# Transformer block with attention, gated linear recurrence and a Strassen feed-forward layer

A Trainium2 kernel in Tile, and a series of changes to it. Each change is traced through the code, then its result is given.

The ramp loop runs over the sixteen 128-row chunks of the model dimension: `ada_block` forms the modulation on VectorE and TensorE, `make_h` writes the normalised, transposed activations as hi/lo pairs in `acts`, and `q_part`, `v_part` and `kv_part` project them. The projections before the feed-forward layer use `mm3`, three matmuls on split operands that accumulate in PSUM, with weights streamed by `load_w` through the three-slot `stage` pool. Attention and a gated recurrence follow, partly as generator chains that `bg.tick()` interleaves with the projections, and their outputs are merged through DRAM buffers. The feed-forward layer runs Strassen-like products numbered 1 to 7 over eleven hidden groups, accumulating several products in one bank chain, then a down projection in two parts. Tile orders conflicting accesses through data dependencies and slot releases, so bank and slot counts decide which tiles may be live together.

## The inputs

The reference program's inputs, by name, type and shape:

~~~text
x: float32 [1, 512, 2048]
c: float32 [1, 2048]
positions: int32 [1, 512]
w_ada: float32 [1, 2048, 12288]
b_ada: float32 [1, 12288]
g_pre_mix: float32 [1, 2048]
g_post_mix: float32 [1, 2048]
g_pre_ffn: float32 [1, 2048]
g_post_ffn: float32 [1, 2048]
w_in: float32 [1, 2048, 9472]
attn_sinks: float32 [1, 16]
w_attn_proj: float32 [1, 1024, 2048]
hg_lower_bounds: float32 [2, 1024]
hg_norm: float32 [1, 128]
w_hgrn_proj: float32 [1, 1024, 2048]
w_out: float32 [1, 2048, 2048]
w_ffn_in: float32 [1, 2048, 11264]
w_ffn_out: float32 [1, 5632, 2048]
~~~

## The kernel

This version passes the check below. Parts that the changes do not touch are left out, as marked.

~~~python
import math
from contextlib import ExitStack
import concourse.bass as bass
import concourse.tile as tile
from concourse import mybir
from concourse._compat import with_exitstack
F32 = mybir.dt.float32
F32R = mybir.dt.float32r
I32 = mybir.dt.int32
AF = mybir.ActivationFunctionType
ALU = mybir.AluOpType
AX = mybir.AxisListType
P = 128
S = 512
NTB = S // P
D = 2048
KC = D // P
HID = 5632
HC = HID // P
HG = 8
EPS = 1e-6
LEVELS = (32, 16, 8, 4, 2, 1, 64)
GRP = 4
NGRP = HC // GRP
DVE_KC = 4
MAGIC = 12582912.0
TWO_PI = 2.0 * math.pi
C1 = 6.28125
C2 = 0.0019350051879882812
C3 = TWO_PI - C1 - C2
PI_DOWN = 3.1415925
FIRST = {"ident": P, "ones": P, "c": KC, "gpre": 2 * KC, "bada": 2 * KC}
REST = {"amask": 256, "hmask": 6 * 32, "sink": 16, "lb": 2 * HG, "hgain": 1, "invf": 8}
class _Background:
    def __init__(self):
        self.waiting, self.live, self.now, self.width = [], [], 0, 2
    def add(self, chain):
        task = [chain, 0]
        self.waiting.append(task)
        return task
    def _step(self, task):
        try:
            task[1] = self.now + (next(task[0]) or 1)
        except StopIteration:
            self.live.remove(task)
            task[0] = None
    def tick(self):
        self.now += 1
        while self.waiting and len(self.live) < self.width:
            task = self.waiting.pop(0)
            task[1] = self.now
            self.live.append(task)
        for task in self.live:
            if task[1] <= self.now:
                self._step(task)
                return
    def finish(self, tasks=None):
        while (self.live or self.waiting) if tasks is None else any(t[0] is not None for t in tasks):
            self.tick()
@with_exitstack
def kernel_body(
# ... lines 62 to 72 left out
    w_kv: bass.AP,
    w_ih: bass.AP,
    w_hg: bass.AP,
    w_gate: bass.AP,
# ... lines 77 to 82 left out
):
# ... lines 84 to 86 left out
    PSUM = bass.MemoryType.PSUM
    const = ctx.enter_context(tc.tile_pool(name="const", bufs=1))
    actx = ExitStack()
    actp = actx.enter_context(tc.tile_pool(name="actp", bufs=1))
    staging = ExitStack()
    stage = staging.enter_context(tc.tile_pool(name="stage", bufs=3))
    dram = ctx.enter_context(tc.tile_pool(name="dram", bufs=1, space=bass.MemoryType.DRAM))
    banks = ExitStack()
    psum = {
        "acc": banks.enter_context(tc.tile_pool(name="psa", bufs=5, space=PSUM)),
        "bg": banks.enter_context(tc.tile_pool(name="psb", bufs=3, space=PSUM)),
    }
    def acc_bank():
        return psum["acc"].tile([P, 512], F32, name="acc", tag="acc")
    def bg_bank():
        return psum["bg"].tile([P, 512], F32, name="bg", tag="bg" if psum["bg"] is not psum["acc"] else "acc")
    ahead = [20]
    def load_w(ap, width=1024):
        with tc.high_priority(offset=ahead[0]):
            raw = stage.tile([P, 1024], F32, name="wraw", tag="wraw")
            hi = stage.tile([P, 1024], F32R, name="whi", tag="whi")
            lo = stage.tile([P, 1024], F32R, name="wlo", tag="wlo")
            nc.sync.dma_start(raw[:, :width], ap)
            nc.scalar.copy(out=hi[:, :width], in_=raw[:, :width])
            nc.vector.tensor_tensor(
                out=lo[:, :width], in0=raw[:, :width], in1=hi[:, :width].bitcast(F32), op=ALU.subtract
            )
        return hi, lo
    def split(hi, lo, src):
        nc.scalar.copy(out=hi, in_=src)
        nc.vector.tensor_tensor(out=lo, in0=src, in1=hi.bitcast(F32), op=ALU.subtract)
    def mm3(pt, a, b, first, last):
        (ahi, alo), (bhi, blo) = a, b
        nc.tensor.matmul(pt, lhsT=ahi, rhs=bhi, start=first, stop=False)
        nc.tensor.matmul(pt, lhsT=ahi, rhs=blo, start=False, stop=False)
        nc.tensor.matmul(pt, lhsT=alo, rhs=bhi, start=False, stop=last)
    def tblock(wap, idx, xs, tok=slice(0, S)):
        pt = acc_bank()[:, tok]
        nk = len(xs)
        for half in range(nk // 8):
            whi, wlo = load_w(wap[idx * (nk // 8) + half])
            for j in range(8):
                k = half * 8 + j
                cs = slice(j * P, (j + 1) * P)
                mm3(pt, (whi[:, cs], wlo[:, cs]), (xs[k][0][:, tok], xs[k][1][:, tok]), k == 0, k == nk - 1)
                if j % 2:
                    bg.tick()
        return pt
# ... lines 135 to 149 left out
    apair = [(actp.tile([P, 2, S], F32R, name=f"ahi{k}"), actp.tile([P, 2, S], F32R, name=f"alo{k}")) for k in range(KC // 2)]
    acts = [(apair[k // 2][0][:, k % 2], apair[k // 2][1][:, k % 2]) for k in range(KC)]
    right = ExitStack()
    vp = right.enter_context(tc.tile_pool(name="vp", bufs=1, side="right"))
    first = const.tile([P, sum(FIRST.values())], F32, name="first")
    rest = vp.tile([P, sum(REST.values())], F32, name="rest")
    pos_i = vp.tile([P, NTB], I32, name="pos_i")
# ... lines 157 to 170 left out
    ab = const.tile([P, 2, 2, KC], F32, name="ab")
    def rstd(ss, n, width, pool):
        r = pool.tile([P, width], F32, name="rstd", tag="rstd", bufs=2)
        nc.vector.tensor_scalar(out=r, in0=ss, scalar1=1.0 / n, scalar2=EPS, op0=ALU.mult, op1=ALU.add)
        nc.scalar.activation(out=r, in_=r, func=AF.Sqrt)
        nc.vector.reciprocal(out=r, in_=r)
        return r
    lb = const.tile([P, HG], F32, name="lb")
    oml = const.tile([P, HG], F32, name="oml")
    cos_t = const.tile([P, NTB, 8], F32, name="cos_t")
    sin_t = const.tile([P, NTB, 8], F32, name="sin_t")
    def prep_tables(pool):
        mx = pool.tile([P, HG], F32, name="lbm")
        e = pool.tile([P, 2, HG], F32, name="lbe")
        nc.vector.tensor_tensor(out=mx, in0=lbr[:, 0], in1=lbr[:, 1], op=ALU.max)
        for i in range(2):
            nc.vector.tensor_tensor(out=e[:, i], in0=lbr[:, i], in1=mx, op=ALU.subtract)
        nc.scalar.activation(out=e, in_=e, func=AF.Exp)
        nc.vector.tensor_tensor(out=mx, in0=e[:, 0], in1=e[:, 1], op=ALU.add)
        nc.vector.reciprocal(out=mx, in_=mx)
        nc.vector.tensor_tensor(out=lb, in0=e[:, 0], in1=mx, op=ALU.mult)
        nc.vector.tensor_scalar(out=oml, in0=lb, scalar1=-1.0, scalar2=1.0, op0=ALU.mult, op1=ALU.add)
        pf = pool.tile([P, NTB], F32, name="posf")
        ang = pool.tile([P, NTB, 8], F32, name="ang")
        n = pool.tile([P, NTB, 8], F32, name="angn")
        nc.vector.tensor_copy(pf, pos_i)
        for tb in range(NTB):
            nc.vector.tensor_scalar(out=ang[:, tb], in0=invf, scalar1=pf[:, tb:tb + 1], scalar2=None, op0=ALU.mult)
        for m in (4096.0, 1.0):
            nc.vector.tensor_scalar(out=n, in0=ang, scalar1=1.0 / (m * TWO_PI), scalar2=MAGIC,
                                    op0=ALU.mult, op1=ALU.add)
            nc.vector.tensor_scalar(out=n, in0=n, scalar1=MAGIC, scalar2=None, op0=ALU.subtract)
            for cc in (C1, C2, C3):
                nc.vector.scalar_tensor_tensor(out=ang, in0=n, scalar=-m * cc, in1=ang,
                                               op0=ALU.mult, op1=ALU.add)
        nc.vector.tensor_scalar(out=ang, in0=ang, scalar1=PI_DOWN, scalar2=-PI_DOWN, op0=ALU.min, op1=ALU.max)
        nc.scalar.activation(out=sin_t, in_=ang, func=AF.Sin)
        nc.scalar.activation(out=n, in_=ang, func=AF.Sin, scale=0.5)
        nc.vector.tensor_tensor(out=n, in0=n, in1=n, op=ALU.mult)
        nc.vector.tensor_scalar(out=cos_t, in0=n, scalar1=-2.0, scalar2=1.0, op0=ALU.mult, op1=ALU.add)
    def ada_acc(pool, tiles, kcs, width, bias_row, bufs):
        acc = pool.tile([P, 512], F32, name="adaacc", tag="adaacc", bufs=2)
# ... lines 213 to 215 left out
        for ap in tiles:
            t = pool.tile([P, 2048], F32, name="ada", tag="ada", bufs=bufs)
# ... lines 218 to 223 left out
        return acc
    hT = acts
    q0_banks = [acc_bank() for _ in range(NTB)]
    v_half = [vp.tile([P, NTB, 512], F32, name=f"v{i}") for i in range(2)]
    left = ExitStack()
    kvp = left.enter_context(tc.tile_pool(name="kvp", bufs=1))
    kv = [kvp.tile([P, 512], F32, name=f"kv{i}") for i in range(2)]
    with tc.tile_pool(name="ramp", bufs=1, reuse_waits="tile") as rp:
        xt = rp.tile([P, NTB, D], F32, name="xt")
        ss = rp.tile([P, NTB], F32, name="ss")
# ... lines 234 to 237 left out
        c_pad = rp.tile([P, KC, 32], F32, name="c_pad")
# ... lines 239 to 241 left out
        for tb in range(NTB):
            nc.scalar.activation(out=v_half[1].rearrange("p n v -> p (n v)"), in_=xt[:, tb], func=AF.Square, accum_out=ss[:, tb:tb + 1])
            r = rstd(ss[:, tb:tb + 1], D, 1, rp)
            nc.vector.tensor_scalar(out=xt[:, tb], in0=xt[:, tb], scalar1=r, scalar2=None, op0=ALU.mult)
        weights = {}
        def ada_block(k):
            pm = bg_bank()
            part = rp.tile([P, 256], F32, name="part", tag="part", bufs=2)
            for t in range(2):
                wt = rp.tile([P, 2048], F32, name="ada", tag="ada", bufs=4)
                nc.sync.dma_start(wt, ada_r[2 * k + t])
                for j in range(8):
                    kc, g = 8 * t + j, j % 4
                    w = wt[:, j * 256:(j + 1) * 256]
                    if kc == 0:
                        nc.vector.tensor_scalar(out=part, in0=w, scalar1=c_sb[:, 0:1], scalar2=None, op0=ALU.mult)
                    elif kc < DVE_KC:
                        nc.vector.scalar_tensor_tensor(out=part, in0=w, scalar=c_sb[:, kc:kc + 1], in1=part,
                                                       op0=ALU.mult, op1=ALU.add)
                    else:
                        nc.tensor.matmul(pm[32 * g:32 * g + 32, 0:256], lhsT=c_pad[:, kc], rhs=w,
                                         start=(kc < DVE_KC + 4), stop=(kc >= 12), tile_position=(0, 32 * g))
            nc.vector.tensor_tensor(out=part, in0=part, in1=pm[:, 0:256], op=ALU.add)
            return pm, part
        def make_h(k, pm, part):
            for i in range(2):
                nc.tensor.matmul(pm[:, 256 + i:257 + i], lhsT=part[:, i * P:(i + 1) * P], rhs=ones[:, 0:1], start=True, stop=True)
            pt = bg_bank()
            for tb in range(NTB):
                nc.tensor.transpose(pt[:, tb * P:(tb + 1) * P], xt[:, tb, k * P:(k + 1) * P], ident)
            nc.vector.tensor_scalar(out=ab[:, 0, 0, k:k + 1], in0=pm[:, 256:257], scalar1=bada1[:, 0, k:k + 1],
                                    scalar2=gpre[:, 0, k:k + 1], op0=ALU.add, op1=ALU.mult)
            nc.vector.tensor_tensor(out=ab[:, 0, 1, k:k + 1], in0=pm[:, 257:258], in1=bada1[:, 1, k:k + 1], op=ALU.add)
            h = rp.tile([P, S], F32, name="h", tag="h", bufs=2)
            nc.scalar.activation(out=h, in_=pt, func=AF.Identity, scale=ab[:, 0, 0, k:k + 1], bias=ab[:, 0, 1, k:k + 1])
            split(acts[k][0], acts[k][1], h)
        def q_part(k):
            if k % 2 == 0:
                weights["q"] = load_w(w_qa[k // 2])
            qhi, qlo = weights["q"]
            cs = slice((k % 2) * 512, (k % 2) * 512 + 512)
            for tb in range(NTB):
                ts_ = slice(tb * P, (tb + 1) * P)
                mm3(q0_banks[tb], (acts[k][0][:, ts_], acts[k][1][:, ts_]), (qhi[:, cs], qlo[:, cs]), k == 0, k == KC - 1)
        def v_part(k):
            vhi, vlo = load_w(w_ih[k // 2])
            for tb in range(NTB):
                ts_ = slice(tb * P, (tb + 1) * P)
                pv = acc_bank() if tb % 2 == 0 else bg_bank()
                for j in range(2):
                    xh = acts[k - 1 + j]
                    cs = slice(j * 512, j * 512 + 512)
                    mm3(pv, (xh[0][:, ts_], xh[1][:, ts_]), (vhi[:, cs], vlo[:, cs]), j == 0, j == 1)
                dst = v_half[0][:, tb]
                if k == 1:
                    nc.vector.tensor_copy(dst, pv)
                else:
                    nc.vector.tensor_tensor(out=dst, in0=dst, in1=pv, op=ALU.add)
        def kv_part(t):
            whi, wlo = load_w(w_kv[t])
            for half in range(2):
                pk = acc_bank() if half == 0 else bg_bank()
                for i in range(2):
                    tb = 2 * half + i
                    ts_ = slice(tb * P, (tb + 1) * P)
                    for j in range(4):
                        xh = acts[4 * t + j]
                        cs = slice(j * 256, j * 256 + 256)
                        mm3(pk[:, i * 256:i * 256 + 256], (xh[0][:, ts_], xh[1][:, ts_]), (whi[:, cs], wlo[:, cs]),
                            i == 0 and j == 0, i == 1 and j == 3)
                if t == 0:
                    nc.vector.tensor_copy(kv[half], pk)
                else:
                    nc.vector.tensor_tensor(out=kv[half], in0=kv[half], in1=pk, op=ALU.add)
        for k in range(KC + 1):
            if k < KC:
                pm, part = ada_block(k)
            if k > 0:
                q_part(k - 1)
            if k < KC:
                make_h(k, pm, part)
            if k > 0 and k % 2 == 0:
                v_part(k - 1)
            if k > 0 and k % 4 == 0:
                kv_part(k // 4 - 1)
            if k == 4:
                prep_tables(rp)
    ahead[0] = 120
    o_dram = dram.tile([HG, P, S], F32, name="o_dram")
    hp = right.enter_context(tc.tile_pool(name="hgw", bufs=1, side="right"))
    def project(hd):
        pq = tblock(w_hg, hd * 3, hT)
        q = hp.tile([P, S], F32, name="q", tag="q", bufs=4)
        nc.scalar.activation(out=q, in_=pq, func=AF.Sigmoid)
        nc.vector.tensor_tensor(out=q, in0=q, in1=pq, op=ALU.mult)
        pf = tblock(w_hg, hd * 3 + 1, hT)
        f = hp.tile([P, S], F32, name="f", tag="f")
        nc.scalar.activation(out=f, in_=pf, func=AF.Sigmoid)
        nc.vector.tensor_scalar(out=f, in0=f, scalar1=oml[:, hd:hd + 1], scalar2=lb[:, hd:hd + 1],
                                op0=ALU.mult, op1=ALU.add)
        key = hp.tile([P, S], F32, name="key", tag="key", bufs=4)
        nc.vector.tensor_scalar(out=key, in0=f, scalar1=-1.0, scalar2=1.0, op0=ALU.mult, op1=ALU.add)
        nc.scalar.activation(out=f, in_=f, func=AF.Ln)
        b = hp.tile([P, S], F32, name="b", tag="b", bufs=4)
        for tb in range(NTB):
            ts_ = slice(tb * P, (tb + 1) * P)
            nc.vector.tensor_tensor_scan(out=b[:, ts_], data0=ones, data1=f[:, ts_], initial=0.0, op0=ALU.mult, op1=ALU.add)
        return q, key, b
    gates = {}
    def project_g(hd):
        pg = tblock(w_hg, hd * 3 + 2, hT)
        gates[hd] = hp.tile([P, S], F32, name="sg", tag="sg", bufs=3)
        nc.scalar.activation(out=gates[hd], in_=pg, func=AF.Sigmoid)
    def recur(hd, q, key, b):
        bc = b.rearrange("p (n t) -> p n t", t=P)
        vh = v_half[hd // 4][:, :, (hd % 4) * P:(hd % 4 + 1) * P]
        kd = xp.tile([P, 3, P], F32, name="kd", tag="kd", bufs=2)
        nc.vector.tensor_tensor(out=kd, in0=bc[:, 0:3, P - 1:P].broadcast_to([P, 3, P]), in1=bc[:, 0:3], op=ALU.subtract)
        nc.scalar.activation(out=kd, in_=kd, func=AF.Exp)
        nc.vector.tensor_tensor(out=kd, in0=kd, in1=key.rearrange("p (n t) -> p n t", t=P)[:, 0:3], op=ALU.mult)
        qe = xp.tile([P, S], F32, name="qe", tag="qe", bufs=2)
        nc.scalar.activation(out=qe, in_=b, func=AF.Exp)
        ebl = xp.tile([P, NTB], F32, name="ebl", tag="ebl", bufs=2)
        nc.vector.tensor_copy(ebl, qe.rearrange("p (n t) -> p n t", t=P)[:, :, P - 1])
        nc.vector.tensor_tensor(out=qe, in0=qe, in1=q, op=ALU.mult)
        X = xp.tile([P, 7, S], F32, name="X", tag="X", bufs=2)
        for li, m in enumerate(LEVELS):
# ... lines 369 to 373 left out
            nc.vector.tensor_tensor(out=xv[:, :, 1], in0=bv[:, :, 1], in1=ref, op=ALU.subtract)
        nc.scalar.activation(out=X, in_=X, func=AF.Exp)
        yield 7 if hd else 10
        pk = bg_bank()
        for tb in range(3):
            nc.tensor.transpose(pk[:, tb * P:(tb + 1) * P], kd[:, tb], ident)
        kdn = xp.tile([P, 3, P], F32, name="kdn", tag="kdn", bufs=2)
        nc.scalar.copy(out=kdn, in_=pk[:, 0:384].rearrange("p (n t) -> p n t", t=P))
        for li, m in enumerate(LEVELS):
            xv = X[:, li].rearrange("p (n a m) -> p n a m", a=2, m=m)
# ... lines 384 to 391 left out
        st = xp.tile([P, 3, P], F32, name="st", tag="st", bufs=2)
        nc.scalar.copy(out=st[:, 0], in_=pu[:, 0:P])
        for tb in (1, 2):
            nc.vector.scalar_tensor_tensor(out=st[:, tb], in0=st[:, tb - 1], scalar=ebl[:, tb:tb + 1],
# ... lines 396 to 398 left out
        for tb in range(NTB):
# ... lines 400 to 412 left out
            pm = xp.tile([P, 6, 32], F32, name="pm", tag="tmp", bufs=2)
# ... lines 414 to 425 left out
        ss = xp.tile([P, NTB], F32, name="hss", tag="hss", bufs=2)
        on = xp.tile([P, NTB, P], F32, name="hon", tag="hon", bufs=2)
# ... lines 428 to 439 left out
        oT = xp.tile([P, S], F32, name="oT", tag="tmp", bufs=2)
# ... lines 441 to 443 left out
    a_dram = dram.tile([8, P, S], F32, name="a_dram")
    def rope(pool, t, tb, nh):
        cs = cos_t[:, tb].unsqueeze(1).broadcast_to([P, nh, 8])
        sn = sin_t[:, tb].unsqueeze(1).broadcast_to([P, nh, 8])
        tmp = pool.tile([P, 4, 8, 8], F32, name="ropet", tag="ropet", bufs=1)
        t1, t2 = t[:, :, 0:8], t[:, :, 8:16]
        nc.vector.tensor_tensor(out=tmp[:, 0, :nh], in0=t1, in1=cs, op=ALU.mult)
        nc.vector.tensor_tensor(out=tmp[:, 1, :nh], in0=t2, in1=sn, op=ALU.mult)
        nc.vector.tensor_tensor(out=tmp[:, 2, :nh], in0=t2, in1=cs, op=ALU.mult)
        nc.vector.tensor_tensor(out=tmp[:, 3, :nh], in0=t1, in1=sn, op=ALU.mult)
        nc.vector.tensor_tensor(out=t1, in0=tmp[:, 0, :nh], in1=tmp[:, 1, :nh], op=ALU.subtract)
        nc.vector.tensor_tensor(out=t2, in0=tmp[:, 2, :nh], in1=tmp[:, 3, :nh], op=ALU.add)
    with tc.tile_pool(name="attw", bufs=1, reuse_waits="tile") as ap_:
        kT = ap_.tile([P, 4, S], F32R, name="kT")
        def prep_k(tb):
            src = kv[tb // 2][:, (tb % 2) * 256:(tb % 2) * 256 + 256]
            kn = ap_.tile([P, 2, 64], F32, name="kn", tag="kn", bufs=2)
            nc.scalar.copy(out=kn, in_=src[:, 0:P].rearrange("p (g d) -> p g d", g=2))
            rope(ap_, kn, tb, 2)
            ks = ap_.tile([P, 2, 2, 2, 64], F32R, name="ks", tag="qT", bufs=3)
# ... lines 464 to 473 left out
        def evac_q(tb, pt):
            qn = ap_.tile([P, 8, 64], F32, name="qn", tag="qn", bufs=4)
            nc.scalar.mul(qn, pt.rearrange("p (h d) -> p h d", h=8), 0.125)
            rope(ap_, qn, tb, 8)
            return qn
        def attend4(g, tb, half, qn):
            h0 = g * 8 + half * 4
            qs = ap_.tile([P, 4, 2, 64], F32R, name="qs", tag="qs", bufs=3)
            split(qs[:, :, 0], qs[:, :, 1], qn[:, half * 4:half * 4 + 4])
            yield 3
            qT = ap_.tile([P, 4, P], F32R, name="qT", tag="qT", bufs=3)
# ... lines 485 to 490 left out
            sb = ap_.tile([P, 4, 256], F32, name="sc", tag="sc", bufs=3)
            m, negm, den, es = (ap_.tile([P, 4], F32, name=nm, tag=nm, bufs=3) for nm in ("m", "negm", "den", "es"))
# ... lines 493 to 517 left out
            for kb in range(k0 // P, 2):
# ... lines 519 to 521 left out
                pT = ap_.tile([P, 512], F32, name="pT", tag="pT", bufs=3)
# ... lines 523 to 531 left out
            at = ap_.tile([P, 2, P], F32, name="at", tag="at", bufs=1)
            nc.scalar.copy(out=at, in_=po[:, 0:256].rearrange("p (j t) -> p j t", j=2))
            nc.gpsimd.dma_start(a_dram[h0 // 2:h0 // 2 + 2, :, tb * P:(tb + 1) * P].rearrange("j p t -> p j t"), at)
        def attend(g, tb, qn):
            return [bg.add(attend4(g, tb, half, qn)) for half in range(2)]
# ... lines 537 to 543 left out
        def ev_q(tb, pt):
            bg.finish(tasks[tb])
            late.extend(attend(1, tb, evac_q(tb, pt)))
# ... lines 547 to 554 left out
    with tc.tile_pool(name="xp", bufs=1, side="right", reuse_waits="tile") as xp:
        scT = [xp.tile([P, NTB, P], F32, name=f"scT{i}") for i in range(2)]
# ... lines 557 to 559 left out
        def ev_v(tb, pt):
            nc.scalar.copy(out=v_half[1][:, tb], in_=pt)
# ... lines 562 to 575 left out
    x1_dram = dram.tile([S, D], F32, name="x1_dram")
    G1p = ExitStack()
    G1 = G1p.enter_context(tc.tile_pool(name="g1", bufs=1, reuse_waits="tile")).tile([P, D], F32, name="G1")
    g2_dram = dram.tile([P, D], F32, name="g2_dram")
    with tc.tile_pool(name="mrg", bufs=1, reuse_waits="tile") as mp:
        def reload(src):
            pairs = []
            with tc.high_priority(offset=200):
                for i in range(0, 8, 2):
                    raw = stage.tile([P, 1024], F32, name="wraw", tag="wraw")
                    nc.sync.dma_start(raw.rearrange("p (a t) -> p a t", a=2), src[i:i + 2].rearrange("a p t -> p a t"))
                    for a in range(2):
                        hh = (mp.tile([P, S], F32R, name=f"bhi{i + a}", tag=f"bhi{i + a}"),
                              mp.tile([P, S], F32R, name=f"blo{i + a}", tag=f"blo{i + a}"))
                        split(hh[0], hh[1], raw[:, a * S:(a + 1) * S])
                        pairs.append(hh)
            return pairs
        def late_ada(pool, i, post):
# ... lines 594 to 606 left out
            else:
# ... lines 608 to 610 left out
                if i >= 12:
                    dst = pool.tile([P, 512], F32, name="g2p", tag="g2p", bufs=2)
# ... lines 613 to 621 left out
        m1 = [mp.tile([P, S], F32, name=f"m1_{i}") for i in range(KC)]
        def gate(pg):
            sg = mp.tile([P, S], F32, name="sgm", tag="sgm", bufs=6)
            nc.scalar.activation(out=sg, in_=pg, func=AF.Sigmoid)
            return sg
# ... lines 627 to 651 left out
    f_dram = dram.tile([7, NGRP, P, 1024], F32, name="f_dram")
    fftx, hidx, rightB, leftA = ExitStack(), ExitStack(), ExitStack(), ExitStack()
    fft = []
    ccp = hidx.enter_context(tc.tile_pool(name="ccp", bufs=1, side="right", reuse_waits="tile"))
    nb = rightB.enter_context(tc.tile_pool(name="nrmb", bufs=1, side="right", reuse_waits="tile"))
    na = leftA.enter_context(tc.tile_pool(name="nrma", bufs=1, reuse_waits="tile"))
    y1 = [nb.tile([P, 2, D], F32, name=f"y1_{half}") for half in range(2)]
    ssq = nb.tile([P, 2, NTB, 4], F32, name="ssq")
    ss = nb.tile([P, 2, NTB], F32, name="ssn")
    junk = [na.tile([P, 512], F32, name=f"junk{i}") for i in range(2)]
    xrs = [na.tile([P, D], F32, name=f"xr{i}") for i in range(2)]
    G1b = na.tile([P, D], F32, name="G1b")
# ... lines 664 to 677 left out
    def rows(half, c):
        return y1[half][:, :, 2 * c * P:(2 * c + 2) * P].rearrange("p i (k t) -> p k i t", k=2)
    def turn(half, c):
        pt = bg_bank().rearrange("p (k i t) -> p k i t", k=2, i=2)
        for kk in range(2):
            k = 2 * c + kk
            for i in range(2):
                nc.tensor.transpose(pt[:, kk, i], y1[half][:, i, k * P:(k + 1) * P], ident)
        for kk in range(2):
            k = 2 * c + kk
            nc.scalar.activation(out=rows(half, c)[:, kk], in_=pt[:, kk], func=AF.Identity, scale=ab[:, 1, 0, k:k + 1],
                                 bias=ab[:, 1, 1, k:k + 1])
    def places(pair, half):
        return [t[:, :, half * 256:half * 256 + 256].rearrange("p k (i t) -> p k i t", i=2) for t in pair]
    def to_h2_first(wait):
        yield wait
        for c in range(8):
            turn(0, c)
            split(*places(apair[c], 0), rows(0, c))
            yield 2
    def to_h2_second(wait):
        yield wait
        def fplace(c, a):
            return [t[:, a].rearrange("p k (i t) -> p k i t", i=2) for t in fx[c]]
# ... lines 702 to 725 left out
    def form(i, kp):
        if i in (1, 5):
            src, sl = acts[kp], slice(0, 256) if i == 1 else slice(256, 512)
        elif i in (2, 4):
            src, sl = acts[kp + 8], slice(0, 256) if i == 2 else slice(256, 512)
        else:
            a = {6: 0, 7: 1, 3: 2}[i]
            return fx[kp // 2][0][:, a, kp % 2], fx[kp // 2][1][:, a, kp % 2]
        return src[0][:, sl], src[1][:, sl]
# ... lines 735 to 737 left out
            def ev(tb, pt, n=n):
                sl = slice(n * 512, (n + 1) * 512)
                nc.scalar.activation(out=junk[tb % 2], in_=pt, func=AF.Square, accum_out=ssq[:, 0, tb, n:n + 1])
                nc.vector.tensor_tensor(out=y1[tb // 2][:, tb % 2, sl], in0=G1b[:, sl], in1=pt, op=ALU.mult)
# ... lines 742 to 753 left out
    psum["acc"] = banks.enter_context(tc.tile_pool(name="psu", bufs=6, space=PSUM, reuse_waits="tile"))
    psum["bg"] = banks.enter_context(tc.tile_pool(name="psv", bufs=2, space=PSUM, reuse_waits="tile"))
    upx = ExitStack()
    ffs = upx.enter_context(tc.tile_pool(name="ffs", bufs=1, reuse_waits="tile"))
    ffx = upx.enter_context(tc.tile_pool(name="ffx", bufs=1, reuse_waits="tile"))
    fx = [(ffx.tile([P, 3, 2, 256], F32R, name=f"fxh{c}"), ffx.tile([P, 3, 2, 256], F32R, name=f"fxl{c}")) for c in range(4)]
    ffw = upx.enter_context(tc.tile_pool(name="ffw", bufs=1, reuse_waits="tile"))
    bg.add(to_h2_second(5))
    def wtile(pool, ap, tag, bufs):
        t = pool.tile([P, 1024], F32, name=tag, tag=tag, bufs=bufs)
        nc.sync.dma_start(t, ap)
        return t
    def wsplit(pool, src):
        hi = pool.tile([P, 1024], F32R, name="bhi", tag="bhi", bufs=3)
        lo = pool.tile([P, 1024], F32R, name="blo", tag="blo", bufs=3)
        split(hi, lo, src)
        return hi, lo
    def sub(out, a, b):
        nc.vector.tensor_tensor(out=out, in0=a, in1=b, op=ALU.subtract)
    def weight_form(i, c, load, kept, keep):
        def plus(out, a, b):
            nc.vector.tensor_tensor(out=out, in0=a, in1=b, op=ALU.add)
# ... lines 776 to 785 left out
        if i == 5:
            if ("t", c) not in kept:
                kept["t", c] = load(0, 0, c, "t")
            plus(kept["t", c], load(0, 1, c, "b"), kept["t", c])
# ... lines 790 to 796 left out
        if i == 7:
            b = load(0, 1, c, "b")
            plus(b, b, kept["q", c])
            return b
        if ("r", c) not in kept:
            kept["r", c] = load(1, 0, c, "b")
        plus(kept["t", c], kept["t", c], kept["r", c])
        return kept["t", c]
    def joined_form(i, c, load, quad, kept):
        def join(t, kh, nh):
            nc.gpsimd.dma_start(t, quad(kh, nh, c), accum_op=ALU.add)
            return t
        with tc.high_priority(offset=80):
            if i in (5, 6, 4):
                if c not in kept:
                    kept[c] = load(0, 0, c, "t")
                return join(kept[c], *{5: (0, 1), 6: (1, 1), 4: (1, 0)}[i])
            t = load(*{3: (1, 1), 7: (0, 1)}[i], c, "b")
            return join(t, 1, 1) if i == 7 else t
    def mm_unit(bank, a, b, kk, first, last):
        cs = slice(kk * 512, (kk + 1) * 512)
        for tb in range(2):
            ts_ = slice(tb * P, (tb + 1) * P)
            (ahi, alo), (bhi, blo) = a, b
            kw = dict(skip_group_check=True)
            nc.tensor.matmul(bank[tb], lhsT=ahi[:, ts_], rhs=bhi[:, cs], start=first, stop=False, **kw)
            nc.tensor.matmul(bank[tb], lhsT=ahi[:, ts_], rhs=blo[:, cs], start=False, stop=False, **kw)
            nc.tensor.matmul(bank[tb], lhsT=alo[:, ts_], rhs=bhi[:, cs], start=False, stop=last, **kw)
    def up_product(j, i, st, keep=True):
        last = j == NGRP - 1
        fresh = {1: "x", 5: "y", 2: "z", 4: "w" if last else ""}.get(i, "")
        if fresh:
            st[fresh] = [acc_bank() for _ in range(2)]
        bank = st[{1: "x", 6: "x", 7: "x", 4: "w" if last else "x", 5: "y", 3: "y", 2: "z"}[i]]
        def quad(kh, nh, c):
            return w_fi[((j * 2 + kh) * 2 + nh) * 4 + c]
        def load(kh, nh, c, tag):
            return wtile(ffs, quad(kh, nh, c), "bq", 10)
        for c in range(4):
            with tc.high_priority(offset=ahead[0]):
                if j < 2 and i not in (1, 2):
                    b = wsplit(ffw, joined_form(i, c, load, quad, st["kept"]))
                else:
                    b = wsplit(ffw, weight_form(i, c, load, st["kept"], keep))
            for kk in range(2):
                mm_unit(bank, form(i, 2 * c + kk), b, kk, bool(fresh) and c == 0 and kk == 0, c == 3 and kk == 1)
                bg.tick()
        def copy(sign=1.0):
            t = ccp.tile([P, 2, 512], F32, name="cc", tag="cc", bufs=2) if i in (1, 4) else fft[0].tile([P, 2, 512], F32, name="cd", tag="cd", bufs=2)
            for tb in range(2):
                if sign < 0:
                    nc.scalar.mul(t[:, tb], bank[tb], sign)
                else:
                    nc.scalar.copy(out=t[:, tb], in_=bank[tb])
            return t
        def add(t, op=ALU.add):
            for tb in range(2):
                nc.vector.tensor_tensor(out=t[:, tb], in0=t[:, tb], in1=bank[tb], op=op)
        if i == 1:
            st["c11"] = copy()
        elif i == 5:
            st["c22"] = copy(-1.0)
        elif i == 6:
            st["c12"] = copy()
        elif i == 3:
            add(st["c12"], ALU.subtract)
        elif i == 2:
            add(st["c11"])
            nc.scalar.activation(out=st["c11"], in_=st["c11"], func=AF.Silu)
        elif i == 4 and last:
            st["c21"] = copy()
        elif i == 7:
            add(st["c22"])
        if i == (7 if last else 4):
            if last:
                sg = st["c21"]
                add(sg)
                nc.scalar.activation(out=sg, in_=sg, func=AF.Silu)
            else:
                sg = fft[0].tile([P, 2, 512], F32, name="cd", tag="cd", bufs=2)
                for tb in range(2):
                    nc.scalar.activation(out=sg[:, tb], in_=bank[tb], func=AF.Silu)
            nc.vector.tensor_tensor(out=st["c22"], in0=st["c22"], in1=sg, op=ALU.mult)
            if not last:
                bg.add(hid_forms(j, st))
        st["done"].add(i)
        if i in (2, 3) and {2, 3} <= st["done"]:
            nc.vector.tensor_tensor(out=st["c11"], in0=st["c11"], in1=st["c12"], op=ALU.mult)
            bg.add(hid_turn(st, 0, st["c11"]) if j < NGRP - 1 else hid_last(j, st))
    def hid_turn(st, half, hid):
        yield 6
        ht = fft[0].tile([P, 4, 256], F32, name=f"ht{half}", tag=f"ht{half}")
        st["ht", half] = ht
        for b in range(2):
            pt = bg_bank().rearrange("p (a t) -> p a t", a=2)
            for a in range(2):
                for tb in range(2):
                    nc.tensor.transpose(pt[:, a, tb * P:(tb + 1) * P], hid[:, tb, (2 * b + a) * P:(2 * b + a + 1) * P], ident)
            nc.scalar.copy(out=ht[:, 2 * b:2 * b + 2], in_=pt)
            yield 1
    def hid_forms(j, st):
        yield from hid_turn(st, 1, st["c22"])
        quad = [st["ht", half].rearrange("p (m a) t -> p a m t", a=2)[:, a] for half in range(2) for a in range(2)]
        a11, a12, a21, a22 = quad
        def tmp():
            return fft[0].tile([P, 2, 256], F32, name="sraw", tag="sraw", bufs=3)
        def put(i, src):
            fs = fft[0].tile([P, 2, 2, 256], F32R, name="fs", tag="fs", bufs=2)
            split(fs[:, 0], fs[:, 1], src)
            nc.gpsimd.dma_start(f_dram[i - 1, j], fs.bitcast(F32).rearrange("p h m t -> p (h m t)"))
        put(1, a11)
        put(2, a12)
        put(4, a22)
        yield 1
        s1 = tmp()
        sub(s1, a21, a22)
        put(5, s1)
        s2 = tmp()
        sub(s2, s1, a11)
        put(6, s2)
        yield 1
        s3 = tmp()
        sub(s3, a11, a21)
        put(7, s3)
        s4 = tmp()
        nc.vector.tensor_tensor(out=s4, in0=a12, in1=s2, op=ALU.add)
        put(3, s4)
    def hid_last(j, st):
        yield from hid_turn(st, 0, st["c11"])
        yield from hid_forms(j, st)
    def group():
        return {"kept": {}, "done": set()}
# ... lines 929 to 934 left out
    fft.append(fftx.enter_context(tc.tile_pool(name="fft", bufs=1, side="right", reuse_waits="tile")))
    for j in range(NGRP):
        st = sts.get(j) or group()
        for i in (5, 6, 3, 7, 4) if j < 2 else (1, 5, 6, 3, 7, 2, 4) if j < NGRP - 1 else (1, 2, 5, 6, 4, 7, 3):
            up_product(j, i, st, keep=not (i == 2 and j == NGRP - 1))
    upx.close()
    actx.close()
    banks.close()
    banks = ExitStack()
    psum["acc"] = psum["bg"] = banks.enter_context(tc.tile_pool(name="psd", bufs=8, space=PSUM, reuse_waits="tile"))
    dnx, drx = ExitStack(), ExitStack()
    dlw = dnx.enter_context(tc.tile_pool(name="dlw", bufs=1, reuse_waits="tile"))
    dlf = dnx.enter_context(tc.tile_pool(name="dlf", bufs=1, reuse_waits="tile"))
    dlt = dnx.enter_context(tc.tile_pool(name="dlt", bufs=1, reuse_waits="tile"))
    def quarter(half, nh, cg, tb):
        return y2[2 * half + tb][:, nh * 1024 + cg * 512:nh * 1024 + cg * 512 + 512]
    where = {"c11": (0, 0), "c12": (0, 1), "c21": (1, 0), "c22": (1, 1)}
    put_to = {1: "c11", 2: "c11", 6: "c12", 3: "c12", 5: "c22", 7: "c22", 4: "c21"}
    def finish_part(tb, col, lo, hi):
        yt, sl = y2[tb], slice(lo, hi)
        jk = dr.tile([P, 1024], F32, name="jk", tag="jk", bufs=1)
        nc.scalar.activation(out=jk[:, :hi - lo], in_=yt[:, sl], func=AF.Square, accum_out=ss3[:, tb, col:col + 1])
        nc.vector.tensor_tensor(out=yt[:, sl], in0=yt[:, sl], in1=G2[:, sl], op=ALU.mult)
    def finish_rows(tb):
        ts_ = slice(tb * P, (tb + 1) * P)
        ssum = dr.tile([P, 1], F32, name="ssum", tag="ssum", bufs=2)
        nc.vector.tensor_reduce(out=ssum, in_=ss3[:, tb], axis=AX.X, op=ALU.add)
        r = rstd(ssum, D, 1, dr)
        for n in range(4):
            sl = slice(n * 512, (n + 1) * 512)
            nc.vector.scalar_tensor_tensor(out=y2[tb][:, sl], in0=y2[tb][:, sl], scalar=r, in1=xr2[tb % 2][:, sl], op0=ALU.mult, op1=ALU.add)
            if n % 2:
                sl = slice(n * 512 - 512, (n + 1) * 512)
                nc.sync.dma_start(out[ts_, sl], y2[tb][:, sl])
    def residual(tb):
        nc.gpsimd.dma_start(xr2[tb % 2], x1_dram[tb * P:(tb + 1) * P])
    def later(i):
        yield 4
        for tb in range(2):
            if i == 1:
                finish_part(tb, 0, 0, 1024)
            elif i == 3:
                finish_part(tb, 1, 1024, 2048)
                finish_rows(tb)
                residual(2 + tb)
            else:
                finish_part(2 + tb, 0, 1024, 2048)
            yield 2
    for part, js in enumerate((range(0, 6), range(6, NGRP))):
        kept, bank = {}, {}
        for i in ((1, 5, 6, 3, 7, 2, 4) if part == 0 else (2, 1, 5, 6, 3, 7, 4)):
            end = part == 1 and i == 4
            chain = {1: "x", 6: "x", 7: "x", 4: "x" if part == 0 else "w", 5: "y", 3: "y", 2: "z"}[i]
            fresh = chain not in bank
            if fresh:
                bank[chain] = [[acc_bank() for _ in range(2)] for _ in range(2)]
            fas = {}
            def quad(kh, nh, c):
                return w_fo[((c[1] * 2 + kh) * 2 + nh) * NGRP + c[0]]
            def load(kh, nh, c, tag):
                return wtile(dlt if tag == "t" else dlq, quad(kh, nh, c), "tq" if tag == "t" else "bq",
                             12 if tag == "t" else 15)
            def evict(cg, tb):
                dst, src = quarter(*where[put_to[i]], cg, tb), bank[chain][cg][tb]
                if part == 0 and i == 5:
                    nc.scalar.mul(dst, src, -1.0)
                elif part == 0 and i in (1, 6, 4):
                    nc.scalar.copy(out=dst, in_=src)
                else:
                    nc.vector.tensor_tensor(out=dst, in0=dst, in1=src, op=ALU.subtract if i in (5, 3) else ALU.add)
                if part == 1 and i == 7:
                    dst = quarter(1, 0, cg, tb)
                    nc.vector.tensor_tensor(out=dst, in0=dst, in1=src, op=ALU.add)
            for j, cg in [(j, cg) for cg in range(2) for j in js] if end else [(j, cg) for j in js for cg in range(2)]:
                with tc.high_priority(offset=ahead[0]):
                    if j not in fas:
                        fas[j] = dlf.tile([P, 2, 2, 256], F32R, name="fa", tag="fa", bufs=6)
                        nc.gpsimd.dma_start(fas[j].bitcast(F32).rearrange("p h m t -> p (h m t)"), f_dram[i - 1, j])
                    b = wsplit(dlw, weight_form(i, (j, cg), load, kept, i != 2 or part == 0))
                for kk in range(2):
                    mm_unit(bank[chain][cg], (fas[j][:, 0, kk], fas[j][:, 1, kk]), b, kk, fresh and j == js[0] and kk == 0,
                            j == js[-1] and kk == 1)
                    bg.tick()
                if end and j == js[-1]:
                    for tb in range(2):
                        evict(cg, tb)
# ... lines 1021 to 1023 left out
            if part == 0 and i == 1:
# ... lines 1025 to 1027 left out
                dlq = dnx.enter_context(tc.tile_pool(name="dlq", bufs=1, reuse_waits="tile"))
                dr = drx.enter_context(tc.tile_pool(name="dr", bufs=1, side="right", reuse_waits="tile"))
                y2 = [dr.tile([P, D], F32, name=f"y2_{tb}") for tb in range(NTB)]
                G2 = dr.tile([P, D], F32, name="G2")
                xr2 = [dr.tile([P, D], F32, name=f"xr2_{tb}") for tb in range(2)]
                ss3 = dr.tile([P, NTB, 3], F32, name="ss3")
                nc.vector.memset(ss3, 0.0)
                nc.gpsimd.dma_start(G2, g2_dram)
                for tb in range(2):
                    residual(tb)
            if not end:
                for tb in range(2):
                    for cg in range(2):
                        evict(cg, tb)
                if part == 1 and i in (1, 3, 7):
                    bg.add(later(i))
    bg.finish()
# ... lines 1045 to 1047 left out
def _t_pack(w):
    k, n = w.shape
    return w.reshape(k // 1024, 8, P, n // P, P).transpose(3, 0, 2, 1, 4).reshape(-1, P, 1024)
def _n_pack(w):
    k, n = w.shape
    return w.reshape(k // 256, 2, P, n // 512, 512).transpose(3, 0, 2, 1, 4).reshape(-1, P, 1024)
def _layout(x, c, positions, w_ada, b_ada, g_pre_mix, g_post_mix, g_pre_ffn, g_post_ffn, w_in, attn_sinks,
# ... lines 1055 to 1060 left out
    bshift1, bscale1, bgate1, bshift2, bscale2, bgate2 = np.split(ba, 6)
    sr = np.concatenate([scale1.reshape(KC, P, KC, P), shift1.reshape(KC, P, KC, P)], axis=3)
    ada_r = sr.reshape(2, 8, P, KC, 256).transpose(3, 0, 2, 1, 4).reshape(2 * KC, P, 2048)
    late = np.concatenate([scale2, shift2, gate1, gate2], axis=1)
    ada_l = late.reshape(4, 4, P, 16, 512).transpose(3, 0, 2, 1, 4).reshape(64, P, 2048)
    bada_l = np.concatenate([bscale2, bshift2, bgate1, bgate2]).reshape(16, 512)
    def cols(v, n):
        return np.asarray(v).reshape(n, P).T
# ... lines 1069 to 1111 left out
def kernel(**inputs):
# ... lines 1113 to 1117 left out
    for name, a in _layout(**inputs).items():
        a = np.ascontiguousarray(a)
        arrays[f"in_{name}_dram"] = a
        args.append(nc.dram_tensor(f"in_{name}_dram", a.shape, mybir.dt.from_np(a.dtype), kind="ExternalInput").ap())
    args.append(nc.dram_tensor("out_0_dram", (S, D), F32, kind="ExternalOutput").ap())
# ... lines 1123 to 1127 left out
~~~

## The check

Each version is built for the chip and then run in the instruction-level simulator with its race detector on. The run must end, and the outputs must be finite and agree with the reference within bounds. A version can fail by a data race (a PSUM bank conflict among them), a semaphore race, a deadlock, NaN or inf, wrong values, a read of memory that it has not written, or a refusal by the build. The simulator fills memory that was never written with NaN and refuses most reads of bytes that still belong to an earlier tile. Tile gives a tile its slot at its first write; tiles of one tag take their slots in the order in which the code first writes them, while other ready work may be reordered; a deadlock over slots is found when the kernel is built.

## Change 1, to the kernel above

~~~diff
--- before.py
+++ after.py
@@ -22,7 +22,7 @@
 LEVELS = (32, 16, 8, 4, 2, 1, 64)
 GRP = 4
 NGRP = HC // GRP
-DVE_KC = 4
+DVE_KC = 8
 MAGIC = 12582912.0
 TWO_PI = 2.0 * math.pi
 C1 = 6.28125
@@ -284,16 +284,16 @@
                 ts_ = slice(tb * P, (tb + 1) * P)
                 mm3(q0_banks[tb], (acts[k][0][:, ts_], acts[k][1][:, ts_]), (qhi[:, cs], qlo[:, cs]), k == 0, k == KC - 1)
         def v_part(k):
-            vhi, vlo = load_w(w_ih[k // 2])
+            w = [load_w(w_ih[k // 2 - 1 + i]) for i in range(2)]
             for tb in range(NTB):
                 ts_ = slice(tb * P, (tb + 1) * P)
                 pv = acc_bank() if tb % 2 == 0 else bg_bank()
-                for j in range(2):
-                    xh = acts[k - 1 + j]
-                    cs = slice(j * 512, j * 512 + 512)
-                    mm3(pv, (xh[0][:, ts_], xh[1][:, ts_]), (vhi[:, cs], vlo[:, cs]), j == 0, j == 1)
+                for j in range(4):
+                    xh = acts[k - 3 + j]
+                    cs = slice((j % 2) * 512, (j % 2) * 512 + 512)
+                    mm3(pv, (xh[0][:, ts_], xh[1][:, ts_]), (w[j // 2][0][:, cs], w[j // 2][1][:, cs]), j == 0, j == 3)
                 dst = v_half[0][:, tb]
-                if k == 1:
+                if k == 3:
                     nc.vector.tensor_copy(dst, pv)
                 else:
                     nc.vector.tensor_tensor(out=dst, in0=dst, in1=pv, op=ALU.add)
@@ -320,10 +320,12 @@
                 q_part(k - 1)
             if k < KC:
                 make_h(k, pm, part)
-            if k > 0 and k % 2 == 0:
+            if k > 0 and k % 4 == 0:
                 v_part(k - 1)
-            if k > 0 and k % 4 == 0:
-                kv_part(k // 4 - 1)
+            if k > 4 and k % 4 == 2:
+                kv_part((k - 6) // 4)
+            if k == KC:
+                kv_part(3)
             if k == 4:
                 prep_tables(rp)
     ahead[0] = 120
~~~

The change raises `DVE_KC` to 8, has `v_part` take four `acts` and two weight tiles every fourth step, and moves the first three `kv_part` calls to later steps. Two things are to be checked: whether the `stage` slots suffice for both pairs that `v_part` holds alongside `weights["q"]`, and whether the new calls cover every weight block once, reading only `acts` already written.

Each `load_w` takes one of three slots of `wraw`, `whi` and `wlo`. `v_part(k - 1)` runs at steps 4, 8, 12 and 16. There `q_part(k - 1)` has an odd argument, so it reuses `weights["q"]` from the step before and is that pair's last reader. One q pair and two new pairs make three. The q matmuls write `q0_banks` and need nothing from `v_part`, so the next `load_w` gets their slot.

`v_part` gets 3, 7, 11 and 15, and `w_ih[k // 2 - 1 + i]` yields blocks 0 to 7 once each. Its `acts[k - 3 + j]` end at `acts[k]`, which `make_h` wrote one step earlier, and `k == 3` makes the first call the copying one. `kv_part` gets 0, 1, 2 at steps 6, 10, 14 and 3 at step 16, with highest `acts` 3, 7, 11 and 15, all written; call 0 copies into `kv`.

In `ada_block`, `kc` 8 to 11 now start and 12 to 15 stop, two matmuls per group. Eight vector terms and eight matmul terms cover all sixteen.

Verdict: it passes the check.

Result: the version passed the check.

## Change 2, to the kernel above

~~~diff
--- before.py
+++ after.py
@@ -992,8 +992,7 @@
             def quad(kh, nh, c):
                 return w_fo[((c[1] * 2 + kh) * 2 + nh) * NGRP + c[0]]
             def load(kh, nh, c, tag):
-                return wtile(dlt if tag == "t" else dlq, quad(kh, nh, c), "tq" if tag == "t" else "bq",
-                             12 if tag == "t" else 15)
+                return wtile(dlt if tag == "t" else dlq, quad(kh, nh, c), "tq" if tag == "t" else "bq", 12)
             def evict(cg, tb):
                 dst, src = quarter(*where[put_to[i]], cg, tb), bank[chain][cg][tb]
                 if part == 0 and i == 5:
~~~

The change lowers the slot count of tag `bq` in pool `dlq` from 15 to 12, the count that `tq` already has. Two things are to be checked: whether the `bq` tiles that `kept` holds across products leave a slot for the next `load` in part 0's twelve `(j, cg)` pairs, and whether the same holds in part 1's ten pairs under its own product order.

Part 0 has `range(0, 6)` and two `cg`, twelve values of `c`. `joined_form` shows the operands: product 3 is quadrant (1, 1), 6 adds it, and 7 is (0, 1) plus it. In `weight_form`, product 7 runs `plus(b, b, kept["q", c])` on a loaded (0, 1), so `kept["q", c]` is quadrant (1, 1), wanted by 6 and 3 earlier. Twelve `kept["t", c]` tiles, still needed by product 4, fill all 12 `tq` slots, so the quadrant tiles are `bq`. When product 7 begins they hold 12 of 12.

Its first `b = load(0, 1, c, "b")` wants a thirteenth. The quadrant tile of that `c` is released only after `plus(b, b, kept["q", c])`, which reads this `b`. The other eleven wait for their own `b` tiles, first written later in the same tag. The circle is closed; product 7's six `fa` tiles and the `tq` tiles stay held behind it.

Part 1 has five `j`, ten pairs. Ten quadrant tiles would leave two slots, but the build cannot get past product 7 of part 0.

Verdict: it deadlocks.

Result: the version deadlocked.

~~~text
DeadlockException: Deadlock detected!
Tile bq_19342 (needed by I-19343, InstDMACopy from kernel.py::764) is waiting for a slot of tag 'bq' (without tag= or offset=, a tile's tag is its name) of pool 'dlq' (bufs=12); all of that tag's slots are held by bq_18890, bq_18909, bq_18930, bq_18949, bq_18970, bq_18989, bq_19010, bq_19029, bq_19050, bq_19069, bq_19090, bq_19109.
Tile tq_20244 (needed by I-20245, InstDMACopy from kernel.py::764) is waiting for a slot of tag 'tq' (without tag= or offset=, a tile's tag is its name) of pool 'dlt' (bufs=12); all of that tag's slots are held by tq_18328, tq_18346, tq_18366, tq_18384, tq_18417, tq_18435, tq_18455, tq_18473, tq_18506, tq_18548, tq_18580, tq_18598.
[cut]
~~~

## Change 3, on top of change 1

~~~diff
--- before.py
+++ after.py
@@ -865,21 +865,14 @@
         elif i == 2:
             add(st["c11"])
             nc.scalar.activation(out=st["c11"], in_=st["c11"], func=AF.Silu)
-        elif i == 4 and last:
-            st["c21"] = copy()
         elif i == 7:
             add(st["c22"])
-        if i == (7 if last else 4):
-            if last:
-                sg = st["c21"]
-                add(sg)
-                nc.scalar.activation(out=sg, in_=sg, func=AF.Silu)
-            else:
-                sg = fft[0].tile([P, 2, 512], F32, name="cd", tag="cd", bufs=2)
-                for tb in range(2):
-                    nc.scalar.activation(out=sg[:, tb], in_=bank[tb], func=AF.Silu)
+        else:
+            sg = fft[0].tile([P, 2, 512], F32, name="cd", tag="cd", bufs=2)
+            for tb in range(2):
+                nc.scalar.activation(out=sg[:, tb], in_=bank[tb], func=AF.Silu)
             nc.vector.tensor_tensor(out=st["c22"], in0=st["c22"], in1=sg, op=ALU.mult)
-            if not last:
+            if j < NGRP - 1:
                 bg.add(hid_forms(j, st))
         st["done"].add(i)
         if i in (2, 3) and {2, 3} <= st["done"]:
~~~

The change drops the last group's separate `c21` path, so every group applies Silu to `bank` and multiplies `st["c22"]` at product 4. Two things are to be checked: whether `bank` and `st["c22"]` hold their complete sums at product 4 in the order `(1, 2, 5, 6, 4, 7, 3)`, and whether a `cd` slot can come free for `sg` there.

In the last group `fresh` for product 4 is `"w"`, so `st["w"]` gets two new banks and `bank` holds product 4 alone. In the other groups product 4 goes to `"x"` after 1, 6 and 7, and that sum is what Silu reads. The order `(1, 2, 5, 6, 4, 7, 3)` also puts 7 after 4, so even `"x"` holds only 1 and 6 then. `st["c22"]` is at that moment only `copy(-1.0)` of product 5, because `add(st["c22"])` belongs to `i == 7`.

So the last group multiplies minus product 5 by Silu of product 4, and product 7 then adds 1 + 6 + 7 to the finished product. `hid_last` passes this to `hid_forms`, which stores it for the down projection: finite numbers, but not the gated hidden values.

The two `cd` slots hold `c22` and `c12` at product 4. `c12` is last read by the multiply into `st["c11"]` at product 3, whose operands do not depend on `sg`. That slot comes free, the build completes, and the wrong hidden values reach the output.

Verdict: it gives wrong values.

Result: the version gave wrong values.

~~~text
output 0 (1, 512, 2048): relative error 3.418e-01 (under 2e-2 is asked for); farthest at (0, 284, 1754): 4.874749660491943 for -3.745047092437744
~~~

## Change 4, to the kernel above

~~~diff
--- before.py
+++ after.py
@@ -842,7 +842,7 @@
                 mm_unit(bank, form(i, 2 * c + kk), b, kk, bool(fresh) and c == 0 and kk == 0, c == 3 and kk == 1)
                 bg.tick()
         def copy(sign=1.0):
-            t = ccp.tile([P, 2, 512], F32, name="cc", tag="cc", bufs=2) if i in (1, 4) else fft[0].tile([P, 2, 512], F32, name="cd", tag="cd", bufs=2)
+            t = ccp.tile([P, 2, 512], F32, name="cc", tag="cc", bufs=2) if i == 1 else fft[0].tile([P, 2, 512], F32, name="cd", tag="cd", bufs=2)
             for tb in range(2):
                 if sign < 0:
                     nc.scalar.mul(t[:, tb], bank[tb], sign)
~~~

The change moves the last group's `c21` copy from tag `cc` in `ccp` to tag `cd` in `fft[0]`, which has two slots. Two things are to be checked: whether a `cd` tile live at product 4, `c12` or `c22`, can be released without anything that depends on `c21`, and whether the `w` banks keep product 4 until the copy has read them.

The last group's order is `(1, 2, 5, 6, 4, 7, 3)`, and `cd` has two slots: `c22` from product 5 and `c12` from product 6. `c21` is the third tile and its copy must wait. Product 7 accumulates in `"x"`, whose earlier readers are the copies at 1 and 6. Product 3 accumulates in `"y"`, whose earlier reader is the copy at 5. Neither needs `c21`. `add(st["c12"], ALU.subtract)` and the multiply of `st["c11"]` by `st["c12"]` then use only `c12`, those banks and the `c11` finished at product 2. After that multiply `c12` is released, and `c21` takes its slot.

Of the six `acc` slots, `"x"`, `"z"` and `"y"` take two each; `"w"` gets those of `"z"` once `add(st["c11"])` at product 2 has read them. Products 7 and 3 have an empty `fresh`, so no later `acc_bank()` in the group asks for the `"w"` slots. The banks are released only after `nc.scalar.copy(out=t[:, tb], in_=bank[tb])`, so product 4 waits there intact. `add(sg)` then adds the completed `"x"`.

Verdict: it passes the check.

Result: the version passed the check.

## Change 5, on top of change 1

~~~diff
--- before.py
+++ after.py
@@ -322,10 +322,8 @@
                 make_h(k, pm, part)
             if k > 0 and k % 4 == 0:
                 v_part(k - 1)
-            if k > 4 and k % 4 == 2:
-                kv_part((k - 6) // 4)
-            if k == KC:
-                kv_part(3)
+            if k > 2 and k % 4 == 2 or k == KC:
+                kv_part((k - 2) // 4 if k < KC else 3)
             if k == 4:
                 prep_tables(rp)
     ahead[0] = 120
~~~

The change merges the two `kv_part` calls into one, under a joint condition and with a new expression for the index. Two things are to be checked: whether the indices passed run through 0, 1, 2 and 3 once each, with 0 first so that `kv` is initialised, and whether `make_h` has written all four `acts` that each `kv_part` call reads.

The condition `k > 2 and k % 4 == 2 or k == KC` holds at steps 6, 10, 14 and 16. The index `(k - 2) // 4` is 1, 2 and 3 there, and step 16 passes 3 again. Index 0 is never passed, so `nc.vector.tensor_copy(kv[half], pk)` under `t == 0` is never issued and `kv` is never initialised. Block 0 of `w_kv` is missed and block 3 is used twice.

`kv_part(1)` at step 6 reads `acts[4 * t + j]`, which are `acts` 4 to 7. `make_h(6)` at that step wrote `acts[6]`, whose hi part is the first half of `ahi3`. The hi part of `acts[7]` is `apair[3][0][:, 1]`, the second half, and `make_h(7)` at step 7 is the first to write it. The dependency follows code order, so that write comes after the read. With `j` at 3, the first matmul of `mm3` takes `lhsT=ahi` from the unwritten half of `ahi3`.

The uninitialised `kv` is met later, since the add into `kv[half]` reads `pk` and must wait for these matmuls. The fault lies in the read of `acts[7]`.

Verdict: it reads memory that it has not written, or goes out of bounds.

Result: the version read memory that it had not written, or went out of bounds.

~~~text
RuntimeError: Attempt to read data for sbuf tensor ahi3_80 (id: 12) accessed memory that's uninitialized
~~~
